# A change to a kernel

A Trainium2 kernel in Tile. Each change is traced through the code before it is run; then its result is given, and at the end why.

## The inputs

From the reference program:

~~~python
D_MODEL = 1024
BATCH = 1
SEQ = 512
DEPTH = 2
CHUNK = 64
N_MEM = 256
D_MIX = D_MODEL
D_A = D_MIX // 2
D_B = D_MIX - D_A
HGRN_KDIM = 128
HGRN_HEADS = D_A // HGRN_KDIM
HGRN_VDIM = D_A // HGRN_HEADS
POOL_WINDOWS = (2, 4, 8, 16)
POOL_GROUPS = len(POOL_WINDOWS)
POOL_CH = D_B // POOL_GROUPS
D_IN = 4 * D_A + D_B
D_FF = ((8 * D_MODEL // 3) + 127) // 128 * 128
XA_HEADS = 4
XA_HEAD_DIM = D_MODEL // XA_HEADS
EPS = 1e-6
kernel_name = 'hymba_hgrn2_pool_macaron_memxattn'
_drawn_inputs = setup_inputs
def setup_inputs(seed: int = 0) -> dict:
    key = jax.random.key(seed)
    ks = jax.random.split(key, 24)
    f32 = jnp.float32
    def nrm(k, shape, scale):
        return jax.random.normal(k, shape, f32) * scale
    def gain(k, shape):
        return 1.0 + 0.1 * jax.random.normal(k, shape, f32)
    L, D, F = DEPTH, D_MODEL, D_FF
    return {
        'x': nrm(ks[0], (BATCH, SEQ, D), 1.0),
        'mem': nrm(ks[1], (BATCH, N_MEM, D), 1.0),
        'ffn1_norm': gain(ks[2], (L, D)),
        'ffn1_w1': nrm(ks[3], (L, D, F), D ** -0.5),
        'ffn1_w3': nrm(ks[4], (L, D, F), D ** -0.5),
        'ffn1_w2': nrm(ks[5], (L, F, D), F ** -0.5),
        'mix_norm': gain(ks[6], (L, D)),
        'w_in': nrm(ks[7], (L, D, D_IN), D ** -0.5),
        'lb_logits': nrm(ks[8], (L, D_A), 1.0),
        'hgrn_norm': gain(ks[9], (L, D_A)),
        'pool_w': nrm(ks[10], (L, POOL_GROUPS, POOL_CH, POOL_CH), POOL_CH ** -0.5),
        'pool_scale': gain(ks[11], (L, D_B)),
        'w_out': nrm(ks[12], (L, D_MIX, D), D_MIX ** -0.5),
        'xa_norm': gain(ks[13], (L, D)),
        'mem_norm': gain(ks[14], (L, D)),
        'xa_wq': nrm(ks[15], (L, D, D), D ** -0.5),
        'xa_wkv': nrm(ks[16], (L, D, 2 * D), D ** -0.5),
        'xa_wo': nrm(ks[17], (L, D, D), D ** -0.5),
        'ffn2_norm': gain(ks[18], (L, D)),
        'ffn2_w1': nrm(ks[19], (L, D, F), D ** -0.5),
        'ffn2_w3': nrm(ks[20], (L, D, F), D ** -0.5),
        'ffn2_w2': nrm(ks[21], (L, F, D), F ** -0.5),
        'final_norm': gain(ks[22], (D,)),
    }
def setup_inputs(seed=0):
    import zlib
    import numpy as np
    out = dict(_drawn_inputs(seed))
    spreads = {}
    factors = {'xa_norm': 4.622, 'mem_norm': 3.164}
    for name, (base, spread) in spreads.items():
        noise = np.random.default_rng([zlib.crc32(name.encode()), seed]).standard_normal(out[name].shape)
        drawn = base * np.exp(spread * noise) if base else spread * noise
        out[name] = __import__('jax').numpy.asarray(drawn.astype(out[name].dtype))
    for name, factor in factors.items():
        out[name] = (out[name] * factor).astype(out[name].dtype)
    return out
~~~

## The kernel

This version passes the check below. Parts that the changes do not touch are left out, as marked.

~~~python
from contextlib import ExitStack
import concourse.bass as bass
import concourse.tile as tile
from concourse import mybir
from concourse._compat import with_exitstack
F32 = mybir.dt.float32
F32R = mybir.dt.float32r
I32 = mybir.dt.int32
AF = mybir.ActivationFunctionType
ALU = mybir.AluOpType
AX = mybir.AxisListType
P = 128
D = 1024
T = 512
M = 256
L = 2
NK = D // P
NT = T // P
DA = 512
H = 4
FF = 2816
NJ = FF // P
EPS = 1e-6
XH = 4
XSCALE = 256.0 ** -0.5
SLOTS = 38
PLAIN = (8, 6, 6, 6)
PARTS = ((0, 8), (8, 16), (16, 22))
VECS = {"ffn1_norm": 8, "mix_norm": 8, "xa_norm": 8, "mem_norm": 8, "ffn2_norm": 8,
        "hgrn_norm": 4, "pool_scale": 4, "lb_logits": 4}
MASKS = (1, 2, 4, 8, 16, 32)
VROW = {}
NV = 0
# ... lines 34 to 37 left out
def trunk_kernel(ctx: ExitStack, tc: tile.TileContext, ap: dict, out: bass.AP):
    nc = tc.nc
    pe, act, dve, pool = nc.tensor, nc.scalar, nc.vector, nc.gpsimd
    const = ctx.enter_context(tc.tile_pool(name="const", bufs=1))
    sp = ctx.enter_context(tc.tile_pool(name="sp", bufs=SLOTS))
    tp = ctx.enter_context(tc.tile_pool(name="tp", bufs=2))
    sm = ctx.enter_context(tc.tile_pool(name="sm", bufs=3))
    pacc = ctx.enter_context(tc.tile_pool(name="pacc", bufs=4, space=bass.MemoryType.PSUM))
    pp = ctx.enter_context(tc.tile_pool(name="pp", bufs=4, space=bass.MemoryType.PSUM))
    def acc_tile():
        return pacc.tile([P, 512], F32, tag="acc", name="acc")
    def ps_tile():
        return pp.tile([P, 512], F32, tag="ps", name="ps")
    def h_pair():
        t = s_tile([P, 2, 512], F32R, "h")
        return t[:, 0], t[:, 1]
    def s_tile(shape, dt, name):
        return sp.tile(shape, dt, tag="s", name=name)
    def split(hi, lo, src, scale=None):
        if scale is None:
            act.copy(hi, src)
            dve.tensor_tensor(lo, src, hi.bitcast(F32), op=ALU.subtract)
        else:
            act.activation(hi, src, AF.Copy, scale=scale)
            dve.scalar_tensor_tensor(lo, src, scale, hi.bitcast(F32), op0=ALU.mult, op1=ALU.subtract)
    def mm3(o, a, b, start, stop, more=False):
        pe.matmul(o, a[0], b[0], start=start, stop=False, skip_group_check=more)
        pe.matmul(o, a[0], b[1], start=False, stop=False, skip_group_check=more)
        pe.matmul(o, a[1], b[0], start=False, stop=stop, skip_group_check=more)
    class Weights:
        SPLIT, LOAD = 5, 7
        def __init__(self):
            self.src, self.raw, self.hl, self.at, self.todo = [], {}, {}, 0, []
        def cols(self, w, c):
            self.src.append((w[c], NK, P))
        def block(self, w, c):
            self.src.append((w[c], w[c + 1]))
        def rows(self, w, k, n, lo, hi):
            self.src.append((w.rearrange("(k p) d -> p k d", p=P)[:, k:k + n, lo:hi], n, hi - lo))
        def project(self, w, nk, order=None):
            for half in range(2):
                for g in groups(nk, order):
                    self.rows(w, g[0], len(g), half * 512, (half + 1) * 512)
        def ahead(self, i, n):
            m = 0
            while i < len(self.src) and m < n:
                yield i
                m += 2 if len(self.src[i]) == 2 else 1
                i += 1
# ... lines 87 to 141 left out
        def step(self):
            while self.todo:
                if next(self.todo[0], self) is self:
                    self.todo.pop(0)
                else:
                    return
        def half(self, i, c, what):
            src, a, b = self.src[i]
            if i not in self.raw:
# ... lines 151 to 155 left out
            else:
                hi, lo = self.hl[i]
                split(hi[:, 4 * c:4 * c + 4], lo[:, 4 * c:4 * c + 4], t)
                if c:
                    self.raw.pop(i)
        def next(self):
            i = self.at
            self.at += 1
            while self.todo:
                self.step()
            block = len(self.src[i]) == 2
            near = any(len(x) == 2 for x in self.src[i:i + 4])
            ahead = [*self.ahead(i, 4 if near else self.SPLIT)]
            if i + 3 == len(self.src) - 1:
                ahead.append(i + 3)
            for j in ahead:
                if j not in self.hl:
                    self.todo.append(self.cut(j))
                    if not block or j == i:
                        while self.todo:
                            self.step()
            for j in self.ahead(i, self.LOAD):
                self.load(j)
            return self.hl.pop(i)
    def groups(nk, order=None):
        order = list(order or range(nk))
        return [order[i:i + 2] for i in range(0, nk, 2)]
    wts = Weights()
    MIX_OUT = [6, 7, 4, 5, 0, 1, 2, 3]
    POOL_ORDER = [3, 2, 1, 0]
# ... lines 186 to 215 left out
    xall = const.tile([P, NK, T], F32, name="xall")
    xT = [xall[:, d] for d in range(NK)]
    vec = const.tile([P, NV], F32, name="vec")
    nc.scalar.dma_start(vec, ap["vec"])
    for c, ce, half in ((0, 1, 0), (1, 2, None), (2, 4, 1), (4, 6, None), (6, 8, None)):
# ... lines 221 to 224 left out
    fixed = const.tile([P, P + 16 + 64 * len(MASKS)], F32, name="fixed")
# ... lines 226 to 231 left out
    ones = const.tile([P, P], F32, name="ones")
    pool.memset(ones, 1.0)
    ones_r = const.tile([P, P], F32R, name="ones_r")
    act.copy(ones_r, ones)
    nhalf = const.tile([P, 4], F32, name="nhalf")
    pool.memset(nhalf, -0.5)
    def vcol(name, l, i):
        c = VROW[name] + VECS[name] * l + i
        return vec[:, c:c + 1]
    lbt = const.tile([P, L, H], F32, name="lbt")
    olb = const.tile([P, L, H], F32, name="olb")
    def lower_bounds():
        at = VROW["lb_logits"]
        lg = [vec[:, at + l * H:at + (l + 1) * H] for l in range(L)]
        lmx = sm.tile([P, H], F32, tag="lmx", name="lmx", bufs=1)
        le = sm.tile([P, L, H], F32, tag="le", name="le", bufs=1)
        lsum = sm.tile([P, H], F32, tag="lsum", name="lsum", bufs=1)
# ... lines 249 to 260 left out
    memr = const.tile([P, M], F32, name="memr")
    def prepare_mem():
# ... lines 263 to 266 left out
        mss = sm.tile([P, 2], F32, tag="mss", name="mss", bufs=1)
        for i in range(2):
            act.activation(mr[i], mr[i], AF.Square, accum_out=mss[:, i:i + 1])
        mrs = sm.tile([P, 2], F32, tag="mrs", name="mrs", bufs=1)
# ... lines 271 to 276 left out
    def col_rsqrt(sq, inv, tag, tile=acc_tile):
        ps = tile()
        for i in range(NT):
            pe.matmul(ps[:, i:i + 1], sq[:, i * P:(i + 1) * P], ones[:, 0:1], start=True, stop=True)
        v = sm.tile([P, NT], F32, tag="v", name="v")
        dve.tensor_scalar(v, ps[:, :NT], inv, EPS, op0=ALU.mult, op1=ALU.add)
        col = sm.tile([P, NT], F32, tag=tag, name=tag)
        pool.tensor_tensor(col, v, nhalf, op=ALU.pow)
        return col
    def diagonals(col, n=NT):
        dg = s_tile([P, 2, NT, P], F32R, "dg")
        hl = sm.tile([P, 2, NT], F32R, tag="chl", name="chl")
        dve.tensor_copy(hl[:, 0, :n], col)
        dve.tensor_tensor(hl[:, 1, :n], col, hl[:, 0, :n].bitcast(F32), op=ALU.subtract)
        eye = ident.rearrange("p (o t) -> p o t", o=1).broadcast_to([P, n, P])
        for c in range(2):
            on = hl[:, c, :n].bitcast(F32).rearrange("p (n o) -> p n o", o=1).broadcast_to([P, n, P])
            dve.tensor_tensor(dg[:, c, :n], eye, on, op=ALU.mult)
        return dg
    def col_to_row(dg, n=NT, tile=acc_tile):
        pr = tile()
        for c in range(2):
            pe.matmul(pr[:, :n * P], ones_r, dg[:, c, :n].rearrange("p a b -> p (a b)"), start=c == 0, stop=c == 1)
        return pr
    class Norm:
        def __init__(self, gain, l, row=True, late=2, rest=2, far=4):
            self.gain, self.l, self.row, self.late, self.rest, self.FAR = gain, l, row, late, rest, far
            self.h = [None] * NK
            self.sq = self.far = None
            self.n = 0
            self.ticks = 0
            self.waiting = []
            self.r = self.col = None
        def add(self, d):
            self.part(d)
            self.square(d)
        def part(self, d):
            hi, lo = h_pair()
            split(hi, lo, xT[d], scale=vcol(self.gain, self.l, d))
            self.h[d] = (hi, lo)
        def square(self, d):
            if self.n == 0 < self.FAR:
                self.far = s = s_tile([P, T], F32, "far")
            else:
                s = tp.tile([P, T], F32, tag="sq", name="sq", bufs=4)
            act.activation(s, xT[d], AF.Square)
            if 0 < self.n < self.FAR:
                nc.gpsimd.dma_start(self.far, s, accum_op=ALU.add)
            elif self.n == self.FAR:
                self.sq = s
            elif self.n > self.FAR:
                dve.tensor_tensor(self.sq, self.sq, s, op=ALU.add)
                if self.far is not None and self.n == self.FAR + 1:
                    dve.tensor_tensor(self.sq, self.sq, self.far, op=ALU.add)
            self.n += 1
        def tick(self):
            self.ticks += 1
            if self.ticks == self.late:
                self.col = col_rsqrt(self.sq, 1.0 / D, "rcol")
                if self.row:
                    self.dg = diagonals(self.col)
            if self.ticks == self.late + self.rest and self.row:
                pr = col_to_row(self.dg)
                self.r = tp.tile([P, T], F32, tag="rrow", name="rrow", bufs=1)
                act.copy(self.r, pr)
                for fn in self.waiting:
                    fn()
        def then(self, fn):
            if self.r is None:
                self.waiting.append(fn)
            else:
                fn()
    def project(nk, parts, f, after, order=None, tiles=(ps_tile, acc_tile), between=()):
        gs = groups(nk, order)
        between = list(between)
        late = []
        for half in range(2):
            accs = [tiles[half]() for _ in range(4)]
            for gi, g in enumerate(gs):
                whl = wts.next()
                n = len(g)
                last = gi == len(gs) - 1
# ... lines 359 to 361 left out
                for c, e in todo:
                    a = (whl[0][:, e, c * P:(c + 1) * P], whl[1][:, e, c * P:(c + 1) * P])
                    mm3(accs[c], a, parts[g[e]], start=gi == 0 and e == 0, stop=last and e == n - 1)
                    if last and e == n - 1:
                        d = half * 4 + c
                        dve.scalar_tensor_tensor(xT[d], accs[c], f, xT[d], op0=ALU.mult, op1=ALU.add)
                        if half:
                            after(d)
                        else:
                            late.append(d)
                if between:
                    between.pop(0)()
                if half:
                    for d in late[:2]:
                        after(d)
                    late = late[2:]
    def col_matmul(ps, parts, n=T, tick=None):
        whl = wts.next()
        for k in range(NK):
            mm3(ps[:, :n], (whl[0][:, k, :], whl[1][:, k, :]), parts[k], start=k == 0, stop=k == NK - 1)
            if tick and k % 2:
                tick()
    HT = T // 2
    class Pairs:
        def __init__(self, norm):
            self.norm = norm
            self.b = {f: tuple(s_tile([P, 4, HT], F32R, f"b{e}") for e in "hl")
                      for f in ("b11", "b21", "b22", "t1", "t2", "t3", "t4")}
            self.open = None
        def operands(self):
            n = self.norm
            top, low = ([s_tile([P, 2, T], F32, x) for _ in range(2)] for x in ("top", "low"))
            def scaled(ts, d0):
                for e in range(d0 % 4, d0 % 4 + 2):
                    dve.scalar_tensor_tensor(ts[e // 2][:, e % 2], xT[d0 // 4 * 4 + e], vcol(n.gain, n.l, d0 // 4 * 4 + e), n.r,
                                             op0=ALU.mult, op1=ALU.mult)
            def part(ts, half):
                return [t[:, :, half * HT:(half + 1) * HT] for t in ts]
            def cut(f, ts):
                hi, lo = self.b[f]
                if len(ts) == 1:
                    split(hi, lo, ts[0])
                else:
                    for i, t in enumerate(ts):
                        split(hi[:, 2 * i:2 * i + 2], lo[:, 2 * i:2 * i + 2], t)
            def sums(fn, a, b):
                t = s_tile([P, 4, HT], F32, "bsum")
                for i in range(2):
                    fn(t[:, 2 * i:2 * i + 2], a[i], b[i])
                return t
            def less(o, a, b):
                dve.tensor_tensor(o, a, b, op=ALU.subtract)
            def both(o, a, b):
                dve.scalar_tensor_tensor(o, a, -1.0, b, op0=ALU.mult, op1=ALU.subtract)
# ... lines 416 to 422 left out
            yield
            t1 = sums(less, b11, b12)
            yield
            cut("t1", [t1])
# ... lines 427 to 432 left out
            yield
            t2 = sums(both, two(t1), b22)
            yield
            cut("t2", [t2])
            yield
            cut("b22", b22)
            yield
            t3 = sums(less, b22, b12)
            yield
            cut("t3", [t3])
            yield
            t4 = sums(both, two(t2), b21)
            yield
            cut("t4", [t4])
        def product(self, ps, a, b, start):
            a, b = self.w[a], self.b[b]
            for k in range(4):
                mm3(ps[:, :HT], (a[0][:, k], a[1][:, k]), (b[0][:, k], b[1][:, k]), start=start and k == 0, stop=k == 3,
                    more=not start)
        def keep(self, ps):
            t = tp.tile([P, HT], F32, tag="keep", name="keep", bufs=6)
            act.copy(t, ps[:, :HT])
            return t
        def block(self, out):
            w = wts.next()
            last, self.open = self.open, None
            self.w = w
            z, y, x = ps_tile(), acc_tile(), acc_tile()
            self.product(z, "a11", "b11", True)
            c1 = self.keep(z)
            wts.step()
            if last:
                last[0]()
            self.w = w
            self.product(y, "s1", "t1", True)
            p5 = self.keep(y)
            wts.step()
            self.product(x, "a12", "b21", True)
            out.add(0, 0, x, c1)
            wts.step()
            if last:
                last[1]()
            self.w = w
            self.product(z, "q", "t2", False)
            u = self.keep(z)
            wts.step()
            self.product(y, "f", "b22", False)
            out.add(0, 1, y, u)
            wts.step()
            def third():
                self.w = w
                self.product(z, "c1", "t3", False)
                out.add(1, 1, z, p5)
            def fourth():
                self.w = w
                self.product(z, "a22", "t4", False)
                out.done(z)
            self.open = third, fourth
        def close(self):
            for fn in self.open or ():
                fn()
            self.open = None
    class Gate:
        def __init__(self):
            self.t = [tp.tile([P, T], F32, tag="gate", name="gate", bufs=4) for _ in range(2)]
        def add(self, i, half, ps, t):
            o = self.t[i][:, half * HT:(half + 1) * HT]
            dve.tensor_tensor(o, ps[:, :HT], t, op=ALU.add)
            if half:
                o = self.t[0] if i == 0 else o
                act.activation(o, o, AF.Silu, scale=-1.0 if i else 1.0)
        def done(self, ps):
            act.activation(self.t[1][:, :HT], ps[:, :HT], AF.Silu, scale=-1.0)
    class Up:
        def __init__(self, gate, a):
            self.gate = gate
            self.a = a
            self.t = [tp.tile([P, T], F32, tag="up", name="up", bufs=3) for _ in range(2)]
        def add(self, i, half, ps, t):
            o = self.t[i][:, half * HT:(half + 1) * HT]
            dve.tensor_tensor(o, ps[:, :HT], t, op=ALU.add)
            if i:
                dve.scalar_tensor_tensor(o, o, -1.0, self.gate.t[1][:, HT:], op0=ALU.mult, op1=ALU.mult)
            elif half:
                dve.tensor_tensor(self.t[0], self.t[0], self.gate.t[0], op=ALU.mult)
                split(self.a[0][0], self.a[0][1], self.t[0])
        def done(self, ps):
            dve.scalar_tensor_tensor(self.t[1][:, :HT], ps[:, :HT], -1.0, self.gate.t[1][:, :HT], op0=ALU.mult, op1=ALU.mult)
            split(self.a[1][0], self.a[1][1], self.t[1])
    def ffn(norm, plain, after, start=None, between=None):
        pairs = operands = None
        def steps(n=-(-14 // (2 * plain - 2))):
            nonlocal pairs, operands
            if norm.r is None:
                return
            if pairs is None:
                pairs = Pairs(norm)
                operands = pairs.operands()
            for _ in range(n):
                next(operands, None)
        for lo, hi in PARTS:
            a = []
            for j in range(lo, hi):
                if j >= plain:
                    ahl = s_tile([P, 2, T], F32R, "ahl")
                    a.append((ahl[:, 0], ahl[:, 1]))
                    if j % 2:
                        gate = Gate()
                        pairs.block(gate)
                        pairs.block(Up(gate, a[-2:]))
                    continue
                if start and j < 2:
                    if j == 0:
                        first = start(norm)
                    p1, p3 = first[2 * j:2 * j + 2]
                else:
                    p1, p3 = ps_tile(), None
                    col_matmul(p1, norm.h, tick=norm.tick)
                t1 = tp.tile([P, T], F32, tag="gate", name="t1", bufs=4)
                def left(p1=p1, t1=t1):
                    dve.tensor_tensor(t1, p1, norm.r, op=ALU.mult)
                    act.activation(t1, t1, AF.Silu)
                norm.then(left)
                steps()
# ... lines 557 to 559 left out
                t3 = tp.tile([P, T], F32, tag="up", name="t3", bufs=3)
                ahl = s_tile([P, 2, T], F32R, "ahl")
                def right(p3=p3, t1=t1, t3=t3, ahl=ahl):
                    dve.tensor_tensor(t3, p3, norm.r, op=ALU.mult)
                    pool.tensor_tensor(t3, t1, t3, op=ALU.mult)
                    split(ahl[:, 0], ahl[:, 1], t3)
                norm.then(right)
# ... lines 567 to 570 left out
            pairs.close()
            if hi == NJ and after is None:
                return a
            project(hi - lo, a, 0.5, after if hi == NJ else (lambda d: None), tiles=(acc_tile, ps_tile),
                    between=[lambda: next(between, None)] * 8 if between and hi == NJ else ())
    def mix(l, norm, mem, after):
        f = [s_tile([P, 2, T], F32, "f") for _ in range(2)]
# ... lines 578 to 581 left out
        pw = s_tile([P, 4, P], F32, "pw")
        nc.sync.dma_start(pw, ap["pool_w"][l])
        for h in range(H):
            ps = ps_tile()
            col_matmul(ps, norm.h, tick=norm.tick)
            def forget(h=h, ps=ps):
                z = tp.tile([P, T], F32, tag="gate", name="z", bufs=4)
                sn = tp.tile([P, T], F32, tag="up", name="sn", bufs=3)
                dve.tensor_tensor(z, ps, norm.r, op=ALU.mult)
                act.activation(sn, z, AF.Sigmoid, scale=-1.0)
                act.activation(z, z, AF.Sigmoid)
                dve.tensor_scalar(f[h // 2][:, h % 2], z, olb[:, l, h:h + 1], lbt[:, l, h:h + 1], op0=ALU.mult, op1=ALU.add)
                dve.tensor_scalar(kg[h // 2][:, h % 2], sn, olb[:, l, h:h + 1], None, op0=ALU.mult)
            norm.then(forget)
        r = norm.r
        for h in range(H):
            ps = ps_tile()
            col_matmul(ps, norm.h)
            dve.tensor_tensor(q[h // 2][:, h % 2], ps, r, op=ALU.mult)
            pool.tensor_tensor(qf[h // 2][:, h % 2], q[h // 2][:, h % 2], f[h // 2][:, h % 2], op=ALU.mult)
        last = []
        def products(a, b):
            t = tp.tile([P, T], F32, tag="sq", name="qk", bufs=4)
            hl = s_tile([P, 2, T], F32R, "qkp")
            pool.tensor_tensor(t if len(a.shape) == 2 else t.rearrange("p (h n) -> p h n", h=2), a, b, op=ALU.mult)
            split(hl[:, 0], hl[:, 1], t)
            return hl
        def column_sums(ps, hl):
            for c in range(2):
                pe.matmul(ps, ones_r, hl[:, c], start=c == 0, stop=c == 1)
        def place(g, m, rows):
            o = atd[g].rearrange("p h i (b e j) -> p (h i) b e j", e=2, j=m)[:, :, :, 1, :]
            src = rows.rearrange("p (x b j) -> p x b j", x=2 * NT, j=m)
            mk = masks[m].rearrange("p (o b j) -> p o b j", o=1, j=m).broadcast_to([P, 2 * NT, 64 // m, m])
            dve.copy_predicated(o, mk, src)
        keys = [None, None]
        def first_halves(g, m):
            keys[g] = tp.tile([P, T], F32, tag="sq", name="keys", bufs=4)
            src = kg[g].rearrange("p h (b e j) -> p h b e j", e=2, j=m)[:, :, :, 0, :]
            if m > 4:
                act.copy(keys[g].rearrange("p (h b j) -> p h b j", h=2, j=m), src)
                return
            for hh in range(2):
                dst = keys[g][:, hh * HT:(hh + 1) * HT].rearrange("p (i j b) -> p i b j", i=NT, j=m)
                act.copy(dst, src[:, hh].rearrange("p (i b) j -> p i b j", i=NT))
        spreads = [s_tile([P, 2, T], F32, "spread") for _ in range(2)]
        for t in spreads:
            pool.memset(t, 0.0)
        spread = {m: spreads[i % 2] for i, m in enumerate((2, 4, 8, 16))}
        packed = [None]
        def dense(g, m):
            ps = ps_tile()
            for hh in range(2):
                for i in range(NT):
                    c = hh * HT + i * 64
                    b = qf[g][:, hh, i * P:(i + 1) * P].rearrange("p (b e j) -> p b e j", e=2, j=m)[:, :, 1, :]
                    pe.matmul(ps[0:64, c:c + 64], keys[g][:, c:c + 64], b, start=True, stop=True)
            if m == 32:
                for b in range(2):
                    src = ps[b * 32:b * 32 + 32].rearrange("p (h i t) -> p h i t", h=2, i=NT)[:, :, :, b * 32:b * 32 + 32]
                    for hh in range(2):
                        dve.tensor_copy(atd[g][b * 64:b * 64 + 32, hh, :, b * 64 + 32:b * 64 + 64], src[:, hh])
                return
            if g == 0:
                packed[0] = s_tile([64, 2, T], F32, "packed")
            act.copy(packed[0][:, g], ps[0:64])
            if g == 1:
                n = max(m, 64 // m)
                for x in range(64 // n):
                    rows = slice(x, P, 2 * m) if m <= 4 else slice(2 * m * x, 2 * m * x + m)
                    nc.scalar.dma_start(spread[m][rows], packed[0][x * n:(x + 1) * n])
        def levels():
            tot = f
            odd = [qf[g].rearrange("p h (n e) -> p h n e", e=2)[:, :, :, 1] for g in range(2)]
            even = [kg[g].rearrange("p h (n e) -> p h n e", e=2)[:, :, :, 0] for g in range(2)]
            near = [[products(q[g][:, hh], kg[g][:, hh]) for hh in range(2)] + [products(odd[g], even[g])] for g in range(2)]
            yield
            for m in (1, 2, 4, 8, 16, 32, 64):
                nb = T // (2 * m)
                tots = [None, None]
                for g in range(2):
# ... lines 663 to 672 left out
                    elif m <= 32:
                        dense(g, m)
                    else:
                        ps = ps_tile()
                        for hh in range(2):
                            for i in range(NT):
                                a = kg[g][:, hh, i * P:i * P + 64]
                                b = qf[g][:, hh, i * P + 64:(i + 1) * P]
                                pe.matmul(ps[0:64, (hh * NT + i) * 64:(hh * NT + i + 1) * 64], a, b, start=True, stop=True)
                        dve.tensor_copy(atd[g][0:64, :, :, 64:128].rearrange("p h i t -> p (h i) t"),
                                        ps[0:64, :].rearrange("p (x t) -> p x t", t=64))
# ... lines 684 to 689 left out
                    nt_ = s_tile([P, 2, nb], F32, "tot") if m == 1 else sm.tile([P, 2, nb], F32, tag=f"tot{m}", name="tot", bufs=2)
                    dve.tensor_tensor(nt_, tv[:, :, :, 0], tv[:, :, :, 1], op=ALU.mult)
                    tots[g] = nt_
                    if m < 32:
                        first_halves(g, 2 * m)
                    if g == 1 and 2 < m <= 32:
                        for x in range(2):
                            place(x, m // 2, spread[m // 2][:, x])
# ... lines 698 to 701 left out
        def states():
            kt = {}
            def turn(h):
                ps = ps_tile()
                for i in range(NT - 1):
                    pe.transpose(ps[:, i * P:(i + 1) * P], kg[h // 2][:, h % 2, i * P:(i + 1) * P], ident)
                kt[h] = tp.tile([P, T], F32, tag="sq", name="kt", bufs=4)
                act.copy(kt[h][:, :(NT - 1) * P], ps[:, :(NT - 1) * P])
            def carry(h):
                g, hh = h // 2, h % 2
                ps = ps_tile()
                for i in range(NT - 1):
                    sl = slice(i * P, (i + 1) * P)
                    pe.matmul(ps[:, sl], kt[h][:, sl], v[i // 2][:, i % 2, h * P:(h + 1) * P], start=True, stop=True)
                s = st[g][:, hh]
                act.copy(s[:, 0], ps[:, :P])
                for i in range(1, NT - 1):
                    dve.scalar_tensor_tensor(s[:, i], s[:, i - 1], last[g][:, hh, i:i + 1], ps[:, i * P:(i + 1) * P],
                                             op0=ALU.mult, op1=ALU.add)
            for h in range(H):
                turn(h)
                yield
                if h:
# ... lines 725 to 727 left out
        def recurrent():
            yield from levels()
            yield from states()
        lev = recurrent()
        def step(n=1):
            for _ in range(n):
                next(lev, None)
        step()
        sg = [s_tile([P, 2, T], F32, "sg") for _ in range(2)]
        for h in range(H):
            ps = ps_tile()
            col_matmul(ps, norm.h)
            t1 = tp.tile([P, T], F32, tag="gate", name="gz", bufs=4)
            t3 = tp.tile([P, T], F32, tag="up", name="gs", bufs=3)
            dve.tensor_tensor(t1, ps, r, op=ALU.mult)
            act.activation(t3, t1, AF.Sigmoid)
            pool.tensor_tensor(sg[h // 2][:, h % 2], t1, t3, op=ALU.mult)
            step(2)
        v = [s_tile([P, 2, DA], F32, "v") for _ in range(2)]
        accs = [acc_tile() for _ in range(NT)]
        for k2 in range(NK // 2):
            wh, wl = wts.next()
            for e in range(2):
                k = 2 * k2 + e
                for i in range(NT):
                    sl = slice(i * P, (i + 1) * P)
                    mm3(accs[i], (norm.h[k][0][:, sl], norm.h[k][1][:, sl]), (wh[:, e], wl[:, e]),
                        start=k == 0, stop=k == NK - 1)
            step(1)
        for i in range(NT):
            dve.tensor_scalar(v[i // 2][:, i % 2], accs[i], norm.col[:, i:i + 1], None, op0=ALU.mult)
        parts = [None] * NK
        pts = {}
        for g in POOL_ORDER:
# ... lines 762 to 765 left out
            for t in (u, sa, sb):
                pool.memset(t[:, :16], 0.0)
            dve.tensor_tensor(u[:, 16:], ps, r, op=ALU.mult)
            src, dst, w_ = u, sa, 1
            while w_ < win:
                pool.tensor_tensor(dst[:, 16:], src[:, 16:], src[:, 16 - w_:16 + T - w_], op=ALU.add)
                src, dst = dst, (sb if dst is sa else sa)
                w_ *= 2
            pt = tp.tile([P, T], F32, tag="gate" if g % 2 else "up", name="pt", bufs=4 if g % 2 else 3)
# ... lines 775 to 779 left out
        def pooled(g):
            ps = ps_tile()
            pe.matmul(ps, pw[:, g], pts[g], start=True, stop=True)
            hi, lo = h_pair()
            split(hi, lo, ps, scale=vcol("pool_scale", l, g))
            parts[4 + g] = (hi, lo)
        o = [None] * H
        def read(h):
            g, hh = h // 2, h % 2
            ps = ps_tile()
            for i in range(NT):
                sl = slice(i * P, (i + 1) * P)
                pe.matmul(ps[:, sl], atd[g][:, hh, i], v[i // 2][:, i % 2, h * P:(h + 1) * P], start=True, stop=i == 0)
                if i:
                    pe.matmul(ps[:, sl], qf[g][:, hh, sl], st[g][:, hh, i - 1], start=False, stop=True)
            sq = tp.tile([P, T], F32, tag="sq", name="osq", bufs=4)
            act.activation(sq, ps, AF.Square)
            ss = sm.tile([P, NT], F32, tag="oss", name="oss")
            dve.reduce_sum(ss, sq.rearrange("p (i d) -> p i d", d=P), axis=AX.X)
            dve.tensor_scalar(ss, ss, 1.0 / P, EPS, op0=ALU.mult, op1=ALU.add)
            col = sm.tile([P, NT], F32, tag="ocol", name="ocol")
            pool.tensor_tensor(col, ss, nhalf, op=ALU.pow)
            o[h] = tp.tile([P, T], F32, tag="gate" if h % 2 else "up", name="o", bufs=4 if h % 2 else 3)
            dve.tensor_tensor(o[h].rearrange("p (i d) -> p i d", d=P), ps.rearrange("p (i d) -> p i d", d=P),
                              col.rearrange("p (i o) -> p i o", o=1).broadcast_to([P, NT, P]), op=ALU.mult)
        def emit(h):
            ps = ps_tile()
            for i in range(NT):
                pe.transpose(ps[:, i * P:(i + 1) * P], o[h][:, i * P:(i + 1) * P], ident)
            t = tp.tile([P, T], F32, tag="sq", name="og", bufs=4)
            dve.scalar_tensor_tensor(t, ps, vcol("hgrn_norm", l, h), sg[h // 2][:, h % 2], op0=ALU.mult, op1=ALU.mult)
            hi, lo = h_pair()
            split(hi, lo, t)
            parts[h] = (hi, lo)
        step(2), pooled(3), step(), pooled(2), step(), pooled(1), step(), read(0), pooled(0), step(2), read(1), read(2), emit(0), read(3), emit(1)
        project(NK, parts, 1.0, after, order=MIX_OUT, tiles=(acc_tile, acc_tile),
                between=[lambda: emit(2), lambda: emit(3), *[lambda: next(mem, None)] * 8])
    def memory(l, mn):
        for k2 in range(NK // 2):
            mt = s_tile([P, 2, M], F32, "mt")
            nc.sync.dma_start(mt, ap["memT"][:, 2 * k2:2 * k2 + 2])
            yield
            dve.tensor_tensor(mt, mt, memr.rearrange("p (o m) -> p o m", o=1).broadcast_to([P, 2, M]), op=ALU.mult)
            t = s_tile([P, 2, 2, M], F32R, "mn")
            for e in range(2):
                k = 2 * k2 + e
                split(t[:, 0, e], t[:, 1, e], mt[:, e], scale=vcol("mem_norm", l, k))
                mn.append((t[:, 0, e], t[:, 1, e]))
            yield
    def xattn(l, norm, mn, after):
        kT = []
        for c in range(NK):
            ps = ps_tile()
            col_matmul(ps, mn, n=M)
# ... lines 834 to 839 left out
        qT = []
        for c in range(NK):
            ps = ps_tile()
            col_matmul(ps, norm.h)
# ... lines 844 to 846 left out
        sr = sm.tile([P, NT], F32, tag="sr", name="sr", bufs=2)
        dve.tensor_scalar(sr, norm.col, XSCALE, None, op0=ALU.mult)
        pr = []
        for i in range(NT):
            sl = slice(i * P, (i + 1) * P)
            pi = s_tile([P, XH, M], F32, "p")
            mx = sm.tile([P, XH], F32, tag="mx", name="mx")
            su = sm.tile([P, XH], F32, tag="su", name="su")
            for hp_ in range(2):
                ps = ps_tile()
                for hh in range(2):
                    h = 2 * hp_ + hh
                    for c in range(2):
                        x = qT[2 * h + c]
                        mm3(ps[:, hh * M:(hh + 1) * M], (x[0][:, sl], x[1][:, sl]), kT[2 * h + c], start=c == 0, stop=c == 1)
                dve.reduce_max(mx[:, 2 * hp_:2 * hp_ + 2], ps.rearrange("p (h m) -> p h m", m=M), axis=AX.X)
                nb_ = mx[:, 2 * hp_:2 * hp_ + 2]
                dve.tensor_scalar(nb_, nb_, sr[:, i:i + 1], -1.0, op0=ALU.mult, op1=ALU.mult)
                for hh in range(2):
                    h = 2 * hp_ + hh
                    act.activation(pi[:, h], ps[:, hh * M:(hh + 1) * M], AF.Exp, bias=mx[:, h:h + 1], scale=sr[:, i:i + 1],
                                   accum_out=su[:, h:h + 1])
            dve.reciprocal(su, su)
            for h in range(XH):
                dve.tensor_scalar(pi[:, h], pi[:, h], su[:, h:h + 1], None, op0=ALU.mult)
            pr.append(pi)
        v = [(s_tile([P, D], F32R, "vh"), s_tile([P, D], F32R, "vl")) for _ in range(2)]
        accs = [acc_tile() for _ in range(4)]
        for k in range(NK):
            wh, wl = wts.next()
            last = k == NK - 1
            for hf in range(2):
                cs = slice(hf * 512, (hf + 1) * 512)
                for i in range(2):
                    sl = slice(i * P, (i + 1) * P)
                    mm3(accs[2 * hf + i], (mn[k][0][:, sl], mn[k][1][:, sl]), (wh[:, 0, cs], wl[:, 0, cs]),
                        start=k == 0, stop=last)
                    if last:
                        split(v[i][0][:, cs], v[i][1][:, cs], accs[2 * hf + i])
        parts = []
        pT = {}
        def turn(h):
            pT[h] = []
            for mc in range(2):
                ps = ps_tile()
                for i in range(NT):
                    pe.transpose(ps[:, i * P:(i + 1) * P], pr[i][:, h, mc * P:(mc + 1) * P], ident)
                t = s_tile([P, 2, T], F32R, "pT")
                split(t[:, 0], t[:, 1], ps)
                pT[h].append((t[:, 0], t[:, 1]))
        def read(h):
            for dc in range(2):
                ps = acc_tile()
                cs = slice(h * 256 + dc * P, h * 256 + (dc + 1) * P)
                for mc in range(2):
                    mm3(ps, (v[mc][0][:, cs], v[mc][1][:, cs]), pT[h][mc], start=mc == 0, stop=mc == 1)
                hi, lo = h_pair()
                split(hi, lo, ps)
                parts.append((hi, lo))
        turn(0), turn(1), read(0), turn(2), read(1), turn(3), read(2), read(3)
        project(NK, parts, 1.0, after)
    def finish(a):
        n = len(a)
        gain = s_tile([P, D], F32, "gain")
        nc.scalar.dma_start(gain, ap["final_norm"].broadcast_to([P, D]))
        y = [s_tile([P, D], F32, "y") for _ in range(NT)]
        ss = sm.tile([P, NT, 2], F32, tag="fss", name="fss", bufs=1)
        def turn(i):
            for hf in range(2):
                ps = ps_tile()
                for c in range(4):
                    pe.transpose(ps[:, c * P:(c + 1) * P], xT[hf * 4 + c][:, i * P:(i + 1) * P], ident)
                act.copy(y[i][:, hf * 512:(hf + 1) * 512], ps)
        tiles = (acc_tile, ps_tile)
        for half in range(2):
            mine = (2 * half, 2 * half + 1)
            accs = {(i, hf): tiles[half]() for i in mine for hf in range(2)}
            w = {}
            tail = [[n - 4, n - 3, n - 2, n - 1]] if half else [[j] for j in range(n - 4, n)]
            for js in [[j] for j in range(n - 4)] + tail:
                for j in js:
                    w[j] = wts.next()
                if not half and js[0] < NT:
                    turn(js[0])
                for i in mine:
                    sl = slice(i * P, (i + 1) * P)
                    final = half and i == mine[1]
                    for hf in range(2):
                        cs = slice(hf * 512, (hf + 1) * 512)
                        for j in js:
                            mm3(accs[i, hf], (a[j][0][:, sl], a[j][1][:, sl]), (w[j][0][:, 0, cs], w[j][1][:, 0, cs]),
                                start=j == 0, stop=j == n - 1)
                        if js[-1] < n - 1:
                            continue
                        yi = y[i][:, cs]
                        dve.scalar_tensor_tensor(yi, accs[i, hf], 0.5, yi, op0=ALU.mult, op1=ALU.add)
                        sq = tp.tile([P, 512], F32, tag="sq", name="fsq", bufs=4)
                        act.activation(sq, yi, AF.Square, accum_out=ss[:, i, hf:hf + 1])
                        if not final:
                            pool.tensor_tensor(yi, yi, gain[:, cs], op=ALU.mult)
                    if js[-1] < n - 1:
                        continue
                    y0, y1 = y[i][:, :512], y[i][:, 512:]
                    if final:
                        dve.tensor_tensor(y0, y0, gain[:, :512], op=ALU.mult)
                    v = sm.tile([P, 1], F32, tag="fv", name="fv")
                    dve.tensor_tensor(v, ss[:, i, 0:1], ss[:, i, 1:2], op=ALU.add)
                    dve.tensor_scalar(v, v, 1.0 / D, EPS, op0=ALU.mult, op1=ALU.add)
                    col = sm.tile([P, 1], F32, tag="fcol", name="fcol")
                    pool.tensor_tensor(col, v, nhalf[:, 0:1], op=ALU.pow)
                    act.activation(y0, y0, AF.Copy, scale=col)
                    nc.scalar.dma_start(out[0, sl, :512], y0)
                    if final:
                        dve.scalar_tensor_tensor(y1, y1, col, gain[:, 512:], op0=ALU.mult, op1=ALU.mult)
                    else:
                        dve.tensor_scalar(y1, y1, col, None, op0=ALU.mult)
                    nc.sync.dma_start(out[0, sl, 512:], y1)
    idle = ps_tile()
    def rest(n):
        for _ in range(n):
            pe.matmul(idle[:, :P], ones, ones, start=True, stop=True)
    rest(13)
    norm = Norm("ffn1_norm", 0, late=1, rest=0, far=0)
    for d in range(NK):
        norm.part(d)
        if d < 4:
            wts.half(d % 2, d // 2, "split")
    def begin(norm):
        ps = [ps_tile(), ps_tile(), acc_tile(), acc_tile()]
        w = {}
        for p, k2 in ((0, 0), (1, 0), (0, 1), (1, 1), (0, 2), (1, 2), (0, 3), (1, 3),
                      (2, 0), (2, 1), (2, 2), (2, 3), (3, 0), (3, 1), (3, 2), (3, 3)):
            if p not in w:
                w[p] = wts.next()
            for k in (2 * k2, 2 * k2 + 1):
                mm3(ps[p], (w[p][0][:, k], w[p][1][:, k]), norm.h[k], start=k == 0, stop=k == NK - 1)
            if p < 2 and k2 < 3:
                rest(2)
            while norm.n < NK and p + k2 > 3:
                norm.square(norm.n)
            if p == 2 and k2 == 2:
                norm.tick()
        return ps
    def early():
        mem = prepare_mem()
        next(mem)
        yield
        yield
        lower_bounds()
        yield
        yield from mem
    for l in range(L):
        nxt = Norm("mix_norm", l)
        if l == 0:
            ffn(norm, PLAIN[0], nxt.add, start=begin, between=early())
        else:
            ffn(norm, PLAIN[2], nxt.add)
        norm, nxt = nxt, Norm("xa_norm", l, row=False)
        mn = []
        mem = memory(l, mn)
        mix(l, norm, mem, nxt.add)
        for _ in mem:
            pass
        norm, nxt = nxt, Norm("ffn2_norm", l)
        xattn(l, norm, mn, nxt.add)
        norm = nxt
        if l + 1 < L:
            nxt = Norm("ffn1_norm", l + 1)
            ffn(norm, PLAIN[1], nxt.add)
            norm = nxt
        else:
            finish(ffn(norm, PLAIN[3], None))
def _layout(inputs):
    import numpy as np
    a = {n: np.asarray(v) for n, v in inputs.items()}
    def cols(w):
        return w.reshape(L, NK, P, -1, P).transpose(0, 3, 2, 1, 4)
    def parts(x):
        return x.T.reshape(NK, P, -1).transpose(1, 0, 2)
    o = {"x": parts(a["x"][0]), "mem": a["mem"][0], "memT": parts(a["mem"][0])}
    s, t = np.arange(P)[:, None], np.arange(64)[None]
    pairs = [(s // (2 * m) == t // m) & (s // m % 2 == 0) for m in MASKS]
    o["fixed"] = np.concatenate([np.eye(P), np.broadcast_to(1 / np.arange(1, 17), (P, 16))] + pairs, 1).astype("float32")
    o["vec"] = np.concatenate([a[n].reshape(-1, P) for n in VECS]).T
    o["final_norm"] = a["final_norm"].reshape(1, D)
    for n in ("ffn1_w1", "ffn1_w3", "ffn2_w1", "ffn2_w3", "w_in", "xa_wq"):
# ... lines 1033 to 1037 left out
    for n in ("ffn1_w2", "ffn2_w2", "w_out", "xa_wo"):
        o[n] = a[n]
    return {n: np.ascontiguousarray(v) for n, v in o.items()}
def kernel(**inputs):
    import concourse.bacc as _bacc
    import concourse.tile as _tile
    from concourse.bass_utils import run_bass_kernel_spmd as _run
    nc = _bacc.Bacc("TRN2", target_bir_lowering=False, num_devices=1)
    arrays, args = {}, {}
    for name, a in _layout(inputs).items():
        arrays[f"in_{name}_dram"] = a
        args[name] = nc.dram_tensor(f"in_{name}_dram", a.shape, mybir.dt.from_np(a.dtype), kind="ExternalInput").ap()
    out = nc.dram_tensor("out_0_dram", (1, T, D), F32, kind="ExternalOutput").ap()
    with _tile.TileContext(nc, schedule_with_timeline_sim=True) as tc:
        trunk_kernel(tc, args, out)
    r = _run(nc, [arrays], core_ids=[0])
    return r.results[0]["out_0_dram"]
~~~

## The check

Each version is built for the chip and then run in the instruction-level simulator with its race detector on. The run must end, and the outputs must be finite and agree with the reference within bounds. A version can fail by a data race, a semaphore race, a deadlock, NaN or inf, wrong values, a read of memory that it has not written, or a refusal by the build. The simulator fills memory that was never written with NaN and refuses most reads of bytes that still belong to an earlier tile. Tile gives a tile its slot at its first write; tiles of one tag take their slots in the order in which the code first writes them, while other ready work may be reordered; a deadlock over slots is found when the kernel is built. The race detector takes semaphore waits and drains, with what follows from them, as order. Queue order serves between TensorE's matmuls and transposes, except in the row-tile case below; on another engine it does not order a compute instruction's write after an earlier compute instruction's read, whatever the distance. It also counts as data races, when nothing orders them, two engines on one PSUM bank and 32-partition quadrant, reads included; two matmuls from different row tiles of one tiling mode into one bank and quadrant; and two Pool instructions in which different Q7 cores both read or both write the same 16 partitions, the cores being counted from each operand's start partition. A wait on an engine's compute instruction covers its earlier compute instructions. Most reads of SBUF or PSUM bytes last written under another tensor's name are refused, padding included.

## Change 1, to the kernel above

~~~diff
--- before.py
+++ after.py
@@ -910,57 +910,74 @@
         gain = s_tile([P, D], F32, "gain")
         nc.scalar.dma_start(gain, ap["final_norm"].broadcast_to([P, D]))
         y = [s_tile([P, D], F32, "y") for _ in range(NT)]
-        ss = sm.tile([P, NT, 2], F32, tag="fss", name="fss", bufs=1)
+        ss = sm.tile([P, NT, 3], F32, tag="fss", name="fss", bufs=1)
         def turn(i):
             for hf in range(2):
                 ps = ps_tile()
                 for c in range(4):
                     pe.transpose(ps[:, c * P:(c + 1) * P], xT[hf * 4 + c][:, i * P:(i + 1) * P], ident)
                 act.copy(y[i][:, hf * 512:(hf + 1) * 512], ps)
+        def add(i, at, ps, lo, hi):
+            yi = y[i][:, lo:hi]
+            dve.scalar_tensor_tensor(yi, ps, 0.5, yi, op0=ALU.mult, op1=ALU.add)
+            sq = tp.tile([P, 512], F32, tag="sq", name="fsq", bufs=4)
+            act.activation(sq[:, :hi - lo], yi, AF.Square, accum_out=ss[:, i, at:at + 1])
+        def sums(i):
+            v = sm.tile([P, 1], F32, tag="fv", name="fv", bufs=4)
+            dve.tensor_tensor(v, ss[:, i, 0:1], ss[:, i, 1:2], op=ALU.add)
+            dve.tensor_scalar(v, v, 1.0 / D, EPS, op0=ALU.mult, op1=ALU.add)
+            return v
+        def scale(i, v, ahead=False):
+            y0, y1, sl = y[i][:, :512], y[i][:, 512:], slice(i * P, (i + 1) * P)
+            col = sm.tile([P, 1], F32, tag="fcol", name="fcol", bufs=4)
+            pool.tensor_tensor(col, v, nhalf[:, 0:1], op=ALU.pow)
+            if ahead:
+                act.activation(y0, y0, AF.Copy, scale=col)
+            else:
+                dve.scalar_tensor_tensor(y0, y0, col, gain[:, :512], op0=ALU.mult, op1=ALU.mult)
+            nc.scalar.dma_start(out[0, sl, :512], y0)
+            dve.scalar_tensor_tensor(y1, y1, col, gain[:, 512:], op0=ALU.mult, op1=ALU.mult)
+            nc.sync.dma_start(out[0, sl, 512:], y1)
         tiles = (acc_tile, ps_tile)
+        w = {}
+        def products(ps, i, js, lo, hi):
+            sl = slice(i * P, (i + 1) * P)
+            for j in js:
+                mm3(ps, (a[j][0][:, sl], a[j][1][:, sl]), (w[j][0][:, 0, lo:hi], w[j][1][:, 0, lo:hi]), start=j == 0, stop=j == n - 1)
         for half in range(2):
             mine = (2 * half, 2 * half + 1)
             accs = {(i, hf): tiles[half]() for i in mine for hf in range(2)}
-            w = {}
-            tail = [[n - 4, n - 3, n - 2, n - 1]] if half else [[j] for j in range(n - 4, n)]
-            for js in [[j] for j in range(n - 4)] + tail:
-                for j in js:
-                    w[j] = wts.next()
-                if not half and js[0] < NT:
-                    turn(js[0])
+            for j in range(n - 4 if half else n):
+                w[j] = wts.next()
+                if not half and j < 2:
+                    turn(j)
                 for i in mine:
-                    sl = slice(i * P, (i + 1) * P)
-                    final = half and i == mine[1]
                     for hf in range(2):
-                        cs = slice(hf * 512, (hf + 1) * 512)
-                        for j in js:
-                            mm3(accs[i, hf], (a[j][0][:, sl], a[j][1][:, sl]), (w[j][0][:, 0, cs], w[j][1][:, 0, cs]),
-                                start=j == 0, stop=j == n - 1)
-                        if js[-1] < n - 1:
-                            continue
-                        yi = y[i][:, cs]
-                        dve.scalar_tensor_tensor(yi, accs[i, hf], 0.5, yi, op0=ALU.mult, op1=ALU.add)
-                        sq = tp.tile([P, 512], F32, tag="sq", name="fsq", bufs=4)
-                        act.activation(sq, yi, AF.Square, accum_out=ss[:, i, hf:hf + 1])
-                        if not final:
-                            pool.tensor_tensor(yi, yi, gain[:, cs], op=ALU.mult)
-                    if js[-1] < n - 1:
-                        continue
-                    y0, y1 = y[i][:, :512], y[i][:, 512:]
-                    if final:
-                        dve.tensor_tensor(y0, y0, gain[:, :512], op=ALU.mult)
-                    v = sm.tile([P, 1], F32, tag="fv", name="fv")
-                    dve.tensor_tensor(v, ss[:, i, 0:1], ss[:, i, 1:2], op=ALU.add)
-                    dve.tensor_scalar(v, v, 1.0 / D, EPS, op0=ALU.mult, op1=ALU.add)
-                    col = sm.tile([P, 1], F32, tag="fcol", name="fcol")
-                    pool.tensor_tensor(col, v, nhalf[:, 0:1], op=ALU.pow)
-                    act.activation(y0, y0, AF.Copy, scale=col)
-                    nc.scalar.dma_start(out[0, sl, :512], y0)
-                    if final:
-                        dve.scalar_tensor_tensor(y1, y1, col, gain[:, 512:], op0=ALU.mult, op1=ALU.mult)
-                    else:
-                        dve.tensor_scalar(y1, y1, col, None, op0=ALU.mult)
-                    nc.sync.dma_start(out[0, sl, 512:], y1)
+                        products(accs[i, hf], i, [j], hf * 512, (hf + 1) * 512)
+                        if j == n - 1:
+                            add(i, hf, accs[i, hf], hf * 512, (hf + 1) * 512)
+                if half and j < 2:
+                    turn(2 + j)
+        i, k = 2, 3
+        js = range(n - 4, n)
+        for j in js:
+            w[j] = wts.next()
+        for hf in range(2):
+            products(accs[i, hf], i, js, hf * 512, (hf + 1) * 512)
+            add(i, hf, accs[i, hf], hf * 512, (hf + 1) * 512)
+            scale(hf, sums(hf))
+        products(accs[k, 0], k, js, 0, 512)
+        add(k, 0, accs[k, 0], 0, 512)
+        dve.tensor_tensor(y[k][:, :512], y[k][:, :512], gain[:, :512], op=ALU.mult)
+        scale(i, sums(i))
+        for q in range(2):
+            lo = 512 + 256 * q
+            products(accs[k, 1][:, 256 * q:256 * q + 256], k, js, lo, lo + 256)
+            add(k, 1 + q, accs[k, 1][:, 256 * q:256 * q + 256], lo, lo + 256)
+            if q == 0:
+                v = sums(k)
+        dve.tensor_scalar(v, ss[:, k, 2:3], 1.0 / D, v, op0=ALU.mult, op1=ALU.add)
+        scale(k, v, ahead=True)
     idle = ps_tile()
     def rest(n):
         for _ in range(n):
~~~

### Trace

Step 1. The hunks, in order, all in `finish`.
- `ss` grows from `[P, NT, 2]` to `[P, NT, 3]`, tag `fss`, one buffer.
- `add`, `sums`, `scale` and `products` become helpers. Tags used: `sq` (4 slots), `fv` and `fcol` (now 4 slots each).
- `w = {}` moves out of the half loop.
- The main loop runs `n` trips in half 0 and `n - 4` in half 1. `turn(0)`, `turn(1)` stay in half 0, while `turn(2)`, `turn(3)` move to half 1, after the products of trips 0 and 1.
- A written-out tail handles rows 2 and 3. The last half-row is cut into two 256-column pieces of `accs[k, 1]`.
- The gain product moves from Pool into `scale` on Vector.

Step 2. Sizes. The last part is `(16, 22)` and `ffn` returns `a` there, so `n = hi - lo = 6` and `n - 4 = 2`. Half 0 runs j = 0..5. Half 1 runs j = 0, 1, and the tail takes j = 2..5. The `wts.next()` calls number 6 + 2 + 4 = 12, the same as before (6 + 2 + 4). The stream of weights stays aligned. Sharing `w` across halves is harmless because half 1 overwrites `w[0]`, `w[1]`, then the tail overwrites `w[2]..w[5]` before use.

Step 3. Sums and the column count. Are all columns of `ss` written before being read? Rows 0, 1 and 2 get columns 0 and 1 from `add(i, hf, ...)`. Row 3 gets column 0 from `add(k, 0, ...)`, then columns 1 and 2 from `add(k, 1 + q, ...)`. `sums(k)` runs at q == 0, after column 1 is written, and gives (s0 + s1)/D + EPS. The closing `dve.tensor_scalar(v, ss[:, k, 2:3], 1.0 / D, v, ...)` adds s2/D, after `add(k, 2, ...)`. The value is the full mean square plus EPS. The pointer scalar `v` is `[P, 1]` float32, a form the Trainium skill's VectorE page allows. Tile orders these accesses by tile history.

Step 4. The gain. For rows 0 to 2, `scale` multiplies each half by `col` and `gain` in one Vector instruction. For row 3, `y[k][:, :512]` is multiplied by `gain` after its square was taken, and `ahead=True` applies only `col`. Each element gets the gain once. Arithmetic agrees with the old form.

Step 5. The split bank of the last accumulator. `accs[k, 1]` was begun over 512 columns by `start=j == 0` in half 1, trip 0. The tail never sets `start` (j = 2..5), so nothing clears the written bits between the two pieces. Piece 0 stops at j = 5, and Vector reads columns 0..255. Piece 1 then writes columns 256..511 of the same bank. Could the read of piece 0 collide with the matmuls of piece 1? Same tile, same bank: Tile's bank-level tracker serializes the pair. How the group check treats a stop on part of a group is not printed, so nothing rests on it.

Step 6. PSUM slots for half 0. `tiles[0]` is `acc_tile`: four accumulators fill the four slots of tag `acc`. `turn(0)` and `turn(1)` call `ps_tile()`, twice each, on tag `ps` with `bufs=4`. Those tiles are written by transposes and read by `act.copy(y[i][...], ps)`. They depend on no accumulator of this half, so their slots come back promptly.

Step 7. PSUM slots for half 1. `tiles[1]` is `ps_tile`, so `accs = {(i, hf): tiles[half]() ...}` creates four `ps` tiles: (2,0), (2,1), (3,0), (3,1). In trip j = 0, `products` writes all four with `start=True`, in that order. They take all 4 slots of `ps`. Next comes `if half and j < 2: turn(2 + j)`, that is `turn(2)`, whose body still reads `ps = ps_tile()`. Its first write is `pe.transpose(ps[:, c * P:(c + 1) * P], ...)`: a fifth live tile on a tag with four slots.

Step 8. Which of the four can be released before `turn(2)` writes? Each accumulator's last access is its `add`:
- (2,0) and (2,1): `add(i, hf, accs[i, hf], ...)` in the tail, with i = 2;
- (3,0): `add(k, 0, accs[k, 0], 0, 512)`;
- (3,1): the two `add(k, 1 + q, ...)` calls.

Each `add` runs `dve.scalar_tensor_tensor(yi, ps, 0.5, yi, ...)`, reading `y[i]`. For i = 2 the bytes come from `turn(2)`, for i = 3 from `turn(3)`. `turn(3)` also needs `ps` tiles, first written after those of `turn(2)`.

Step 9. Can reordering escape it? Tile may move ready work, so some of the tail's matmuls for (2,0) could pass the blocked transposes on TensorE; they need only `a`, `w` and an accumulator already in a slot. That advances the products, but not `add(2, 0)`, which needs `y[2][:, :512]`. Writing that needs `act.copy` from the fifth tile, which needs a slot freed by some accumulator. The chain closes: the fifth tile waits for a release, every release waits for an `add`, and every `add` waits for a `turn`, all of which sit at or behind the fifth tile. Could the `turn` tile go first, ahead of the accumulators? Tiles of one tag are first written in code order, and all four accumulators are written before `turn(2)` in the code. Could `acc` slots serve? Half 0's four `acc` tiles become free after their adds, but `turn` asks only for tag `ps` in pool `pp`.

Step 10. Did the old code meet the same demand? It called `turn(js[0])` under `not half and js[0] < NT`, so all four turns ran in half 0, while `ps` held no accumulator. Moving two of them to half 1 creates the cycle, and no printed line opens another slot.

Step 11. Remaining places. `fv` and `fcol` hold four tiles each for rows 0 to 3, enough without reuse. `sq[:, :hi - lo]` is written only as far as needed and never read back. Pool's `pow` touches SBUF only. Space growth is a few bytes per partition.

Step 12. Weighing. The slot cycle on tag `ps` is certain on every schedule and is met as the kernel is built, before any value could be compared. The split accumulator is the only other doubtful access, and it comes later. The forecast is a deadlock over PSUM slots at `turn(2)` in half 1.

Verdict before the run: it deadlocks (chance of passing: 3 in 100).

### Result

The version deadlocked.

~~~text
DeadlockException: Deadlock detected!
Tile ps_19218 (needed by I-19219, InstMatmult from kernel.py::918) is waiting for a slot of tag 'ps' (without tag= or offset=, a tile's tag is its name) of pool 'pp' (bufs=4); all of that tag's slots are held by ps_19198, ps_19199, ps_19200, ps_19201.
If the tiles on a line above must be live at the same time, raise bufs= for their tag or give some of them another tag.
  line 1068, in kernel: with _tile.TileContext(nc, schedule_with_timeline_sim=True) as tc:
~~~

## Trying a fix

Steps 7 to 9 found this. ps_19218 is the first tile of turn(2); ps_19198 to ps_19201 are half 1's accumulators, filling all bufs=4 slots. The repair must supply another tag for turns 2 and 3: acc, freed by half 0's adds.

~~~diff
--- before.py
+++ after.py
@@ -914,5 +914,5 @@
         def turn(i):
             for hf in range(2):
-                ps = ps_tile()
+                ps = ps_tile() if i < 2 else acc_tile()
                 for c in range(4):
                     pe.transpose(ps[:, c * P:(c + 1) * P], xT[hf * 4 + c][:, i * P:(i + 1) * P], ident)
~~~

Turns 2 and 3 now wait only for half 0's four acc tiles, whose adds need only turns 0 and 1, so no cycle remains; PSUM keeps its eight banks. The first fault may have hidden two others: the group check on the split accs[k, 1], stopped in two pieces after one full-width start, and the later first writes of y[2] and y[3] on tag s. Neither is shown to fail, so a pass is likelier. Chance of passing: 80 in 100.

The patched version stopped with an error in the simulator.

~~~text
RuntimeError: I-19349: start=False matmul into ps_19201 outside an open accumulation group in that PSUM bank (none started, already stopped, or the data belongs to another group): missing start=True?
~~~

### A second try, on top of the first

The deadlock is gone, and a fault it hid now shows. I-19349 is a start=False matmul into ps_19201, the fourth accumulator of half 1, accs[k, 1]. Its one group was started 512 columns wide at j = 0. In the tail, products(..., js, lo, lo + 256) with q = 0 ends with stop at j == n - 1, which closes the group for the bank. The q = 1 call then adds j = 2 to 5 with no group open. The change's two-piece loop set this off. A repair must give each piece its own start and stop. Two starts in one bank would clear each other's written bits, so the second piece gets a bank of its own, an acc slot, from j = 0 on. No other accumulator is stopped in parts.

~~~diff
--- before.py
+++ after.py
@@ -948,4 +948,6 @@
             mine = (2 * half, 2 * half + 1)
             accs = {(i, hf): tiles[half]() for i in mine for hf in range(2)}
+            if half:
+                ends = accs[3, 1], acc_tile()
             for j in range(n - 4 if half else n):
                 w[j] = wts.next()
@@ -954,4 +956,9 @@
                 for i in mine:
                     for hf in range(2):
+                        if i == 3 and hf:
+                            for q in range(2):
+                                lo = 512 + 256 * q
+                                products(ends[q][:, :256], i, [j], lo, lo + 256)
+                            continue
                         products(accs[i, hf], i, [j], hf * 512, (hf + 1) * 512)
                         if j == n - 1:
@@ -973,6 +980,6 @@
         for q in range(2):
             lo = 512 + 256 * q
-            products(accs[k, 1][:, 256 * q:256 * q + 256], k, js, lo, lo + 256)
-            add(k, 1 + q, accs[k, 1][:, 256 * q:256 * q + 256], lo, lo + 256)
+            products(ends[q][:, :256], k, js, lo, lo + 256)
+            add(k, 1 + q, ends[q][:, :256], lo, lo + 256)
             if q == 0:
                 v = sums(k)
~~~

Each piece now has one group in its own bank, started at j = 0 and stopped at j = 5, so the group check has nothing to refuse and Vector reads a bank whose group is closed. Tag acc holds one more live tile; turns 2 and 3 pass four short-lived tiles through the other three slots, each freed by its copy. The later first writes on tag s built already. What remains is a fault later in the tail, which looks unlikely. Chance of passing: 90 in 100.

The patched version passed the check.

The run confirms that the patched version builds and agrees with the reference; it was not run on a chip. Both faults are cured without undoing the change, though the first patch alone did not pass and the second was run only on top of it. It gives up one `acc` slot during half 1 and the 512-column products of `accs[3, 1]` at j = 0 and 1. "The repair must supply another tag" is too strong: running turns 2 and 3 before half 1's accumulators would also break the cycle. "A repair must give each piece its own start and stop" is too strong as well: `mm3` has a `more` argument that sets `skip_group_check`, and `Pairs.product` uses it to add with `start=False` to a bank whose group has been stopped, in the kernel that passes.

## Why change 1 failed

Two rules decide the case. By the stated Tile behaviour, tiles of one tag take slots in the order of their first writes in the code. Before the change all four turns ran in half 0, where the accumulators used tag `acc` and the `ps` slots recycled.

The second rule comes from the simulator's message: a matmul with `start=False` that does not set `skip_group_check` needs an open accumulation group in its bank. A `stop=True` on 256 columns had closed the group for the whole bank. Before the change, each accumulator of `finish` had one full-width series of products with one stop at its end, so no matmul followed the stop.

That second refusal is the checker's. The Trainium skill's PSUM page says that the last-matmul flag has no observable effect on trn2, and that a matmul without the first flag adds wherever the written bit is set. The bits of both pieces were set at j = 0, so by that page the split bank would have summed correctly. There the patch cures the fault for the check.

On a chip. The build stops while the instructions are being ordered, so no program exists and nothing reaches a chip.

The trace in hindsight. The forecast of a deadlock was right, and steps 7 to 9 decided it. Recounted, `n` is 22 - 16 = 6, `wts.next()` is called 6 + 2 + 4 = 12 times, and four accumulators plus one turn tile make five against bufs=4. Step 9 rightly dismissed reordering and, since `turn` drew only from `ps`, the `acc` slots; the same observation shows where free slots were.

Step 5 left open how the group check treats a stop on part of a group. The first try's run settled that: it refuses the products of the second piece. Step 12 was right to rank that access second, since the build stopped before it could be met. The patched version keeps the two pieces and gives each its own bank, start and stop.

To carry over. When a change moves a helper that draws a PSUM tile into a phase where accumulators hold every slot of the same tag, count the live tiles there, and check whether releasing any accumulator depends on what that helper writes. When it also cuts an accumulator's last products into pieces, check that no piece adds, without `skip_group_check`, to a group that an earlier piece has stopped.
